# A change to a kernel

A Trainium2 kernel in raw Bass. Each change is traced through the code before it is run; then its result is given, and at the end why.

## The inputs

From the reference program:

~~~python
D_MODEL = 1024
BATCH = 1
SEQ = 256
DEPTH = 1
GRID_W = 64
CTX_LEN = 256
N_Q_HEADS = 8
N_KV_HEADS = 2
HEAD_DIM = 64
GROUP = N_Q_HEADS // N_KV_HEADS
ATTN_DIM = N_Q_HEADS * HEAD_DIM
KV_DIM = N_KV_HEADS * HEAD_DIM
CONV_DIM = D_MODEL - ATTN_DIM
MIX_DIM = ATTN_DIM + CONV_DIM
CONV_K = 3
OFF_K = ATTN_DIM
OFF_V = OFF_K + KV_DIM
OFF_B = OFF_V + KV_DIM
OFF_C = OFF_B + CONV_DIM
OFF_U = OFF_C + CONV_DIM
MIX_IN_DIM = OFF_U + CONV_DIM
D_FF = 2816
N_MOD = 9
ROPE_THETA = 10000.0
Q_BLOCK = 128
ATTN_SCALE = HEAD_DIM ** -0.5
EPS = 1e-6
A_GROUPS = 4
A_GROUP_DIM = 128
A_WIDTH = A_GROUPS * A_GROUP_DIM
CHUNK = 128
N_HEADS = 4
HEAD_DIM_2 = 128
B_WIDTH = N_HEADS * HEAD_DIM_2
KV_LATENT = 256
ROT_DIM = HEAD_DIM_2 // 4
IDX_HEADS = 4
IDX_DIM = 64
IDX_ROT = IDX_DIM // 4
TOPK_MAX = 256
ROPE_THETA_2 = 500000.0
N_BRANCHES = 2
PEER_HEADS = 8
PEER_KEY_DIM = 256
PEER_HALF = PEER_KEY_DIM // 2
N_KEYS = 128
N_EXPERTS = N_KEYS * N_KEYS
PEER_TOPK = 16
PEER_BLOCK = 128
def setup_inputs(seed=0):
    out = dict(first_inputs(seed))
    for name, value in second_inputs(seed + 1).items():
        if name != "x":
            out[name + "_2"] = value
    return out
def setup_inputs(seed=0):
    import zlib
    import numpy as np
    out = dict(_drawn_inputs(seed))
    spreads = {}
    factors = {'norm_ffn1': 3.909,
     'q_norm': 5.591,
     'k_norm': 5.942,
     'attn_out_norm': 3.184,
     'conv_out_norm': 3.26,
     'norm_ffn2': 3.898,
     'norm1_g_2': 2.845,
     'v_norm_g_2': 26.821,
     'v_norm_b_2': 25.757,
     'kv_norm_g_2': 8.0,
     'q_norm_g_2': 8.0,
     'k_norm_g_2': 8.0,
     'norm2_g_2': 37.784,
     'spatial_b_2': 3.754}
    for name, (base, spread) in spreads.items():
        noise = np.random.default_rng([zlib.crc32(name.encode()), seed]).standard_normal(out[name].shape)
        drawn = base * np.exp(spread * noise) if base else spread * noise
        out[name] = __import__('jax').numpy.asarray(drawn.astype(out[name].dtype))
    for name, factor in factors.items():
        out[name] = (out[name] * factor).astype(out[name].dtype)
    return out
~~~

## The kernel

This version passes the check below. Parts that the changes do not touch are left out, as marked.

~~~python
from contextlib import ExitStack
import numpy as np
import concourse.bass as bass
from concourse import mybir
F32 = mybir.dt.float32
U32 = mybir.dt.uint32
I32 = mybir.dt.int32
ALU = mybir.AluOpType
ACT = mybir.ActivationFunctionType
AX = mybir.AxisListType.X
EPS = 1e-6
BIG = 1e30
NS = 8
NSP = 4
AHEAD = 3
FR = mybir.dt.float32r
CV = {}
CVN = 0
for _n, _w in [("c2", 16), ("b_ada", 72), ("g_ffn1", 8), ("g_mix", 8), ("g_ffn2", 8), ("g_fin", 8),
               ("g_n1", 8), ("g_n2", 8), ("qn", 1), ("kn", 1), ("conv", 12), ("aon", 4), ("con", 4),
               ("kvn", 2), ("qn2", 1), ("kn2", 1)]:
    CV[_n] = (CVN, CVN + _w)
    CVN += _w
KC = {}
KCN = 0
# ... lines 26 to 29 left out
class Queue:
    def __init__(self, sem):
        self.sem, self.count, self.items, self.seen = sem, 0, [], {}
    def wait(self, *tokens):
        for t in tokens:
            if t is None:
                continue
            if isinstance(t, list):
                self.wait(*t)
                continue
            sem, value = t
            if self.seen.get(sem.name, 0) >= value:
                continue
            self.seen[sem.name] = value
            self.items.append(lambda e, s=sem, v=value: e.wait_ge(s, v))
    def do(self, fn, *tokens):
        self.wait(*tokens)
        self.count += 1
        self.items.append(lambda e: fn(e).then_inc(self.sem, 1))
        return (self.sem, self.count)
    def quiet(self, fn, *tokens):
        self.wait(*tokens)
        self.items.append(fn)
    def dma(self, dst, src, sem, *tokens):
        self.wait(*tokens)
        self.items.append(lambda e: e.dma_start(dst, src).then_inc(sem, 16))
    def run(self, eng):
        for f in self.items:
            f(eng)
def program(nc, T, out, dbg=None):
    ctx = ExitStack()
    with ctx:
        def sb(name, shape, dt=F32):
            return ctx.enter_context(nc.sbuf_tensor(name, shape, dt))
        def sem(name):
            return ctx.enter_context(nc.semaphore(name))
        pe, dv, ac, po, sp = (Queue(sem("q_" + n)) for n in ("pe", "dve", "act", "pool", "sp"))
        psum = [ctx.enter_context(nc.psum_tensor(f"ps{i}", [128, 512], F32)) for i in range(8)]
        ring = sb("ring", [128, NS, 1024])
        with ExitStack() as once:
            WR, HR, AR = (once.enter_context(nc.sbuf_tensor(n, [128, w], FR))
                          for n, w in (("WR", 8192), ("HR", 8192), ("AR", 11264)))
        WF, HF, AA = (sb(n, [128, w]) for n, w in (("WF", 8192), ("HF", 8192), ("AF", 11264)))
        WS = WR[:, :].rearrange("p (s h c) -> p s h c", s=NSP, h=2)
        Hs = HR[:, :].rearrange("p (h k t) -> p h k t", h=2, k=8)
        XT = sb("XT", [128, 8, 512])
        AB = sb("AB", [128, 6144])
        F = sb("F", [128, 3, 512])
# ... lines 78 to 81 left out
        M = sb("M", [128, 72, 2])
# ... lines 83 to 88 left out
        def C(n):
            return cv[:, CV[n][0]:CV[n][1]]
        def K(n):
            return kc[:, KC[n][0]:KC[n][1]]
        free = {i: None for i in range(8)}
        turn = [0, [0, 1, 2, 3, 4, 5]]
        held = set()
        def bank():
            while True:
                b = turn[1][turn[0] % len(turn[1])]
                turn[0] += 1
                if b not in held:
                    return b
        s_w = [sem(f"w{i}") for i in range(NS)]
        s_hi, s_lo = sem("s_hi"), sem("s_lo")
        raw_free = []
        ws_free = []
        hooks = []
        def fetch(src, n_cols, *first):
            n = len(raw_free)
            dst = ring[:, n % NS, 0:n_cols]
            sp.dma(dst, src, s_w[n % NS], raw_free[n - NS] if n >= NS else None, *first)
            raw_free.append(None)
            return dst, (s_w[n % NS], 16 * (n // NS + 1)), n
        def load(src, nk, nc_):
            dst, t, n = fetch(src, nk * nc_)
            return dst.rearrange("p (k c) -> p k c", k=nk), t, n
        def load_split(src, nk, nc_):
            cols = nk * nc_
            dst, (ws, wv), n = fetch(src, cols)
            m = len(hooks)
            hook = ([], [])
            hooks.append(hook)
            ac.items.append(lambda e: [f(e) for f in hook[0]])
            dv.items.append(lambda e: [f(e) for f in hook[1]])
            at = hooks[max(0, m - AHEAD)]
            hi, lo = WS[:, m % NSP, 0, 0:cols], WS[:, m % NSP, 1, 0:cols]
            gone = ws_free[m - NSP] if m >= NSP else None
            at[0].append(lambda e: e.wait_ge(ws, wv))
            if gone:
                at[0].append(lambda e: e.wait_ge(*gone))
            at[0].append(lambda e: e.copy(hi, dst).then_inc(s_hi, 1))
            at[1].append(lambda e: e.wait_ge(s_hi, m + 1))
            at[1].append(lambda e: e.tensor_tensor(lo, dst, hi.bitcast(F32), ALU.subtract).then_inc(s_lo, 1))
            raw_free[n] = (s_lo, m + 1)
            ws_free.append(None)
            return [v.rearrange("p (k c) -> p k c", k=nk) for v in (hi, lo)], (s_lo, m + 1), m
        def mm3(o, l, r, first, last, *tokens, mark=False):
            for i, (a, b_) in enumerate(((0, 0), (0, 1), (1, 0))):
                f = (lambda e, i=i, a=a, b_=b_: e.matmul(o, l[a], r[b_], start=(first and i == 0),
                                                        stop=(last and i == 2)))
                if (last or mark) and i == 2:
                    return pe.do(f, *tokens)
                pe.quiet(f, *tokens)
        def group(o, pairs, *tokens):
            n = len(pairs)
            for i, (l, r) in enumerate(pairs):
                f = (lambda e, l=l, r=r, i=i: e.matmul(o, l, r, start=(i == 0), stop=(i == n - 1)))
                if i == n - 1:
                    t = pe.do(f, *tokens)
                else:
                    pe.quiet(f, *tokens)
            return t
        def group3(o, ls, rs, *tokens):
            n = len(ls)
            for i in range(n):
                t = mm3(o, ls[i], rs[i], i == 0, i == n - 1, *tokens)
            return t
        def parts(dst, src, *tokens):
            t = dv.do(lambda e: e.tensor_copy(dst[0], src), *tokens)
            return dv.do(lambda e: e.tensor_tensor(dst[1], src, dst[0].bitcast(F32), ALU.subtract), t)
        def Hp(k, a, b_):
            return (Hs[:, 0, k, a:b_], Hs[:, 1, k, a:b_])
        s_c = sem("s_c")
        ncst = [0]
        def const(dst, src):
            sp.dma(dst, src, s_c)
            ncst[0] += 16
        s_x = [sem("s_x0"), sem("s_x1")]
        s_sb = sem("s_sb")
        const(cv[:, :], T["cvec"])
        const(K("ones"), T["kcst"][:, KC["ones"][0]:KC["ones"][1]])
        c_in = (s_c, 32)
        sbc = AB[:, 0:2048].rearrange("p (s k) -> p s k", s=2)
        junk = AB[:, 2048:3072]
        for i, n in enumerate(("c", "cctx")):
            sp.dma(sbc[:, i, :], T[n].partition_broadcast(128), s_sb)
        x_in = [(s_x[0], 16), (s_x[1], 16)]
        s_c2 = sem("s_c2")
        s_c3 = sem("s_c3")
        k_in = (s_c3, 32)
        def const_rest():
            sp.dma(kc[:, 0:KC["ones"][0]], T["kcst"][:, 0:KC["ones"][0]], s_c3)
            sp.dma(kc[:, KC["ones"][1]:KCN], T["kcst"][:, KC["ones"][1]:KCN], s_c3)
            for i, n in enumerate(("vg", "vb", "bs")):
                sp.dma(bc[:, i, :], T[n].partition_broadcast(128), s_c2)
            sp.dma(wsp, T["wsp"], s_c2)
            sp.dma(posi, T["pos"].partition_broadcast(128), s_c2)
        bc = AB[:, 4096:5632].rearrange("p (i c) -> p i c", i=3)
        wsp = AB[:, 5632:6144]
        posi = AB[:, 3328:3584].bitcast(I32)
        c2_in = (s_c2, 80)
        t_sc = ac.do(lambda e: e.activation(sc2[:, :], C("c2"), ACT.Silu), c_in)
        t_sb = ac.do(lambda e: e.activation(AB[:, 0:2048], AB[:, 0:2048], ACT.Silu), (s_sb, 32))
        scv = sc2[:, :].rearrange("p (k s) -> p k s", k=8)
        m_tok = {}
        ada = [2 * 8]
        BA = C("b_ada")
        def ada_dve(idx, j):
            i = 8 * idx + j
            n = 2 if idx < 5 else 1
            dst, tw, s_ = fetch(T["w_adaT"][i], 1024)
            for q in range(n):
                o = dst if q == n - 1 else junk
                t = dv.do(lambda e, q=q, o=o: e.tensor_tensor_reduce(
                    o, dst, sbc[:, q, :], 1.0, 0.0, ALU.mult, ALU.add, Mr[:, i, q:q + 1]), tw, t_sb,
                    t_junk[0] if o is junk else None)
                if o is junk:
                    t_junk[0] = t
            raw_free[s_] = t
            return t
        def ada_tiles(n):
            for _ in range(n):
                i = ada[0]
                if i == 72:
                    return
                ada[0] += 1
                idx, j = divmod(i, 8)
                t = ada_dve(idx, j)
                if j == 7:
                    n_ = 2 if idx < 5 else 1
                    bb = BA[:, 8 * idx:8 * idx + 8].unsqueeze(2).broadcast_to([128, 8, n_])
                    m_tok[idx] = tok_ada[0] = dv.do(lambda e, idx=idx, n_=n_, bb=bb: e.tensor_tensor(
                        M[:, 8 * idx:8 * idx + 8, 0:n_], Mr[:, 8 * idx:8 * idx + 8, 0:n_], bb, ALU.add), t, c_in)
        tok_ada = [None]
        t_junk = [None]
        def ada_pe(j):
            b = 3 + j
            for q, idx in enumerate((1, 0)):
                w, tw, s_ = load(T["w_ada"][8 * idx + j], 8, 128)
                raw_free[s_] = t = group(psum[b][:, 2 * q:2 * q + 2],
                                         [(w[:, k, :], scv[:, k, :]) for k in range(8)], tw, t_sc, free[b])
            return t
        def ada_add(j, t):
            b = 3 + j
            for q, idx in enumerate((1, 0)):
                free[b] = dv.do(lambda e, q=q, idx=idx: e.tensor_scalar(
                    M[:, 8 * idx + j, :], psum[b][:, 2 * q:2 * q + 2], BA[:, 8 * idx + j:8 * idx + j + 1], None,
                    ALU.add), t, c_in)
            return free[b]
        def ada_pair(j):
            for idx in (1, 0):
                t = ada_dve(idx, j)
                t = dv.do(lambda e, idx=idx: e.tensor_scalar(
                    M[:, 8 * idx + j, :], Mr[:, 8 * idx + j, :], BA[:, 8 * idx + j:8 * idx + j + 1], None,
                    ALU.add), t, c_in)
            return t
# ... lines 246 to 249 left out
        def half(n, N):
            w = N // 256
            while True:
                n[0] += n[0] % w
                q = n[0] % 4
                n[0] += w
                if n is nR or not kept.intersection(range(q, q + w)):
                    return q, w
        class Squares:
            def __init__(self, N, n, lhs="ones"):
                self.N, self.n, self.lhs, self.i = N, n, lhs, 0
            def add(self, src, tok_, scale=1.0, via=None, gone=None):
                N = self.N
# ... lines 263 to 268 left out
                elif self.i == self.n - 1:
# ... lines 270 to 276 left out
                    self.last = (q, w, via, ta)
                else:
                    if via is None:
                        q, w = half(nsq, N)
                        via, gone = sqf[:, 256 * q:256 * (q + w)], sqt[q:q + w]
                    else:
                        q = None
                    ta = ac.do(lambda e: e.activation(via, src, ACT.Square, scale=scale), tok_, gone, c_in)
                    self.ta = po.do(lambda e: e.tensor_tensor(self.sum, self.sum, via, ALU.add), ta, self.ta)
                    if q is not None:
                        sqt[q:q + w] = [self.ta] * w
                self.i += 1
                return self.ta
            def flush(self):
                self.b = b = bank()
                kw = None if self.lhs == "ones" else k_in
                one = self.n == 1
                f = lambda e: e.matmul(psum[b][:, 0:self.N], K(self.lhs), self.sum, start=True, stop=one)
# ... lines 295 to 302 left out
            def root(self, inv, mul=None):
                assert self.i == self.n
                self.flush()
                q, w = half(nR, self.N)
                r = Rf[:, 256 * q:256 * (q + w)]
                src = psum[self.b][:, 0:self.N]
                if mul is None:
                    t1 = dv.do(lambda e: e.tensor_scalar(r, src, inv, EPS, ALU.mult, ALU.add), self.t)
                    free[self.b] = t1
                else:
                    t1 = dv.do(lambda e: e.scalar_tensor_tensor(out=r, in0=src, scalar=inv, in1=mul[0],
                                                                op0=ALU.mult, op1=ALU.mult), self.t, mul[1])
                    free[self.b] = t1
                    t1 = dv.do(lambda e: e.tensor_scalar(r, r, EPS, None, ALU.add), t1)
                t2 = dv.do(lambda e: e.reciprocal(r, r), t1)
                t3 = ac.do(lambda e: e.activation(r, r, ACT.Sqrt), t2)
                return r, t3
        def rms(srcs, N, inv, toks, lhs="ones"):
            a = Squares(N, len(srcs), lhs)
            for s, t in zip(srcs, toks):
                a.add(s, t)
            return a.root(inv)
        ft = [None, None, None]
        nf = [0]
        def shifted(k, f, ns, td, sh, *ws):
            for s in range(ns):
                c_ = slice(256 * s, 256 * s + 256)
                hi, lo = Hp(k, 256 * s, 256 * s + 256)
                th = ac.do(lambda e, s=s, c_=c_, hi=hi: e.activation(
                    hi, F[:, f, c_], ACT.Identity, bias=sh[:, s:s + 1]), td[s], *ws)
                t = dv.do(lambda e, s=s, c_=c_, hi=hi, lo=lo: e.scalar_tensor_tensor(
                    out=lo, in0=F[:, f, c_], scalar=sh[:, s:s + 1], in1=hi.bitcast(F32), op0=ALU.add,
                    op1=ALU.subtract), th)
            return t
        def modulated(gain, ishift, N, toks, ht_free, root=None):
            for i in (ishift, ishift + 1):
                while i not in m_tok:
                    ada_tiles(1)
            ns = N // 256
            sh, scl = M[:, 8 * ishift:8 * ishift + 8, :], M[:, 8 * ishift + 8:8 * ishift + 16, :]
            tc = dv.do(lambda e: e.scalar_tensor_tensor(
                out=co[:, :, 0:ns], in0=scl[:, :, 0:ns], scalar=1.0,
                in1=C(gain).unsqueeze(2).broadcast_to([128, 8, ns]), op0=ALU.add, op1=ALU.mult),
                m_tok[ishift + 1], m_tok[ishift], c_in)
            r, tr = root() if root else rms([XT[:, k, 0:N] for k in range(8)], N, 1.0 / 1024, toks)
            done, late = [], None
            def rest(k, f, td):
                done.append(shifted(k, f, ns, td, sh[:, k, :], ht_free))
                ft[f] = done[-1]
            for k in range(8):
                f = nf[0] % 3
                nf[0] += 1
                td = []
                for s in range(ns):
                    a = slice(256 * s, 256 * s + 256)
                    td.append(dv.do(lambda e, k=k, s=s, a=a, f=f: e.scalar_tensor_tensor(
                        out=F[:, f, a], in0=XT[:, k, a], scalar=co[:, k, s:s + 1], in1=r[:, a],
                        op0=ALU.mult, op1=ALU.mult), tc, tr, toks[k], ft[f]))
                if late:
                    rest(*late)
                late = (k, f, td)
            rest(*late)
            return done
        def scaled(gain, srcs, N, toks, rr, dst, *ws):
            r, tr = rr
            return [dv.do(lambda e, k=k: e.scalar_tensor_tensor(
                out=dst(k), in0=srcs[k], scalar=C(gain)[:, k:k + 1], in1=r, op0=ALU.mult, op1=ALU.mult),
                tr, toks[k], *ws) for k in range(len(srcs))]
        def plain(gain, srcs, N, toks, inv, dst, *ws, lhs="ones"):
            return scaled(gain, srcs, N, toks, rms(srcs, N, inv, toks, lhs), dst, *ws)
        def scaled_parts(gain, srcs, N, toks, rr, dst, *ws):
            r, tr = rr
            done = []
            for k in range(len(srcs)):
                f = nf[0] % 3
                nf[0] += 1
                td = dv.do(lambda e, k=k, f=f: e.scalar_tensor_tensor(
                    out=F[:, f, 0:N], in0=srcs[k], scalar=C(gain)[:, k:k + 1], in1=r, op0=ALU.mult,
                    op1=ALU.mult), tr, toks[k], ft[f])
                done.append(parts(dst(k), F[:, f, 0:N], td, *ws))
                ft[f] = done[-1]
            return done
        def project(wsrc, rhs, N, toks, *ws):
            b = bank()
            nk = len(rhs)
            at = 0
            while at < nk:
                n = min(8, nk - at)
                (wh, wl), tw, m = load_split(wsrc[:, at * 128:(at + n) * 128], n, 128)
                for k in range(n):
                    i = at + k
                    t = mm3(psum[b][:, 0:N], (wh[:, k, :], wl[:, k, :]), rhs[i], i == 0, i == nk - 1,
                            tw, free[b], toks[i], *ws, mark=(k == n - 1))
                ws_free[m] = t
                at += n
            return b, t
        sgt = [None, None]
        def ffn(win, wout, N, gain, im, toks, act_free, ht_free, more=(0, 0), root=None, after=None):
            h = root if isinstance(root, list) else modulated(gain, im, N, toks, ht_free, root)
            rounds = [range(0, 22)] if N == 256 else [range(0, 11), range(11, 22)]
            nj = len(rounds[0])
            Ar = AR[:, :].rearrange("p (h k t) -> p h k t", h=2, k=nj)
            tm, new = None, [None] * 8
            for rn, js in enumerate(rounds):
                at = []
                for i, j in enumerate(js):
                    b1, t1 = project(T[win][j], [Hp(k, 0, N) for k in range(8)], N, h)
                    ada_tiles(more[0] + (more[0] > 0 and i == 5))
                    b2, t2 = project(T[win][22 + j], [Hp(k, 0, N) for k in range(8)], N, h)
                    q = j % 2
                    ta = ac.do(lambda e, q=q, b1=b1: e.activation(sg[:, q, 0:N], psum[b1][:, 0:N], ACT.Silu),
                               t1, sgt[q])
                    free[b1] = ta
                    td = dv.do(lambda e, q=q, b2=b2: e.tensor_tensor(
                        sg[:, q, 0:N], sg[:, q, 0:N], psum[b2][:, 0:N], ALU.mult), ta, t2)
                    free[b2] = td
                    sgt[q] = td = parts((Ar[:, 0, i, :], Ar[:, 1, i, :]), sg[:, q, 0:N], td, act_free)
                    at.append(td)
                while im + 2 not in m_tok:
                    ada_tiles(1)
                if tm is None:
                    ns = N // 256
                    tm = dv.do(lambda e: e.tensor_scalar(
                        m2h[:, :, 0:ns], M[:, 8 * im + 16:8 * im + 24, 0:ns], 0.5, None, ALU.mult), m_tok[im + 2])
                for d in range(8):
                    b, t = project(T[wout][d][:, 128 * js[0]:128 * js[0] + 128 * nj],
                                   [(Ar[:, 0, k, :], Ar[:, 1, k, :]) for k in range(nj)], N, at)
                    for s in range(N // 256):
                        a = slice(256 * s, 256 * s + 256)
                        td = dv.do(lambda e, d=d, s=s, a=a, b=b: e.scalar_tensor_tensor(
                            out=XT[:, d, a], in0=psum[b][:, a], scalar=m2h[:, d, s:s + 1], in1=XT[:, d, a],
                            op0=ALU.mult, op1=ALU.add), t, tm, new[d])
                    free[b] = td
                    new[d] = td
                    ada_tiles(more[1])
                    if after and rn == len(rounds) - 1:
                        after(d, td)
                act_free = t
            return new, t
        def copy_out(eng, dst, b, src, *tokens):
            if eng is ac:
                t = ac.do(lambda e: e.copy(dst, src), *tokens)
            else:
                t = dv.do(lambda e: e.tensor_copy(dst, src), *tokens)
            free[b] = t
            return t
        dumps = []
        def dump(name, ap, *toks):
            if dbg is not None and name in dbg:
                dumps.append((dbg[name], ap))
                s = sem("dbg_" + name)
                po.dma(dbg[name], ap, s, *toks)
                for q_ in (dv, ac):
                    q_.wait((s, 16))
        acc = []
        tp = [ada_pe(0)]
        for k in range(0, 8, 4):
            sp.dma(XT[:, k:k + 4, :], T["xT"][:, k:k + 4, :], s_x[k // 4])
        td5 = ada_pair(5)
        tp.append(ada_pe(1))
        a = Squares(512, 8)
        for k in range(8):
            f = k % 3
            ta = a.add(XT[:, k, :], x_in[k // 4], via=F[:, f, :], gone=ft[f])
            ft[f] = ta if k else None
        h1 = [None] * 8
        pend_ = []
        def first_h(j, tm):
            t = dv.do(lambda e: e.scalar_tensor_tensor(
                out=co[:, j, :], in0=M[:, 8 + j, :], scalar=1.0, in1=C("g_ffn1")[:, j:j + 1].broadcast_to([128, 2]),
                op0=ALU.add, op1=ALU.mult), tm)
            f = nf[0] % 3
            nf[0] += 1
            td = []
            for s in range(2):
                c_ = slice(256 * s, 256 * s + 256)
                td.append(dv.do(lambda e, s=s, c_=c_: e.scalar_tensor_tensor(
                    out=F[:, f, c_], in0=XT[:, j, c_], scalar=co[:, j, s:s + 1], in1=r1_[:, c_],
                    op0=ALU.mult, op1=ALU.mult), t, tr1, ft[f]))
            if pend_:
                last_h(*pend_.pop())
            pend_.append((j, f, td))
        def last_h(j, f, td):
            h1[j] = ft[f] = shifted(j, f, 2, td, M[:, j, :])
        td6 = ada_pair(6)
        r1_, tr1 = a.root(1.0 / 1024)
        tp.append(ada_pe(2))
        first_h(5, td5)
        first_h(6, td6)
        first_h(0, ada_add(0, tp[0]))
        td7 = ada_pair(7)
        tp += [ada_pe(j) for j in range(3, 5)]
        first_h(1, ada_add(1, tp[1]))
        first_h(7, td7)
        for j in range(2, 5):
            first_h(j, ada_add(j, tp[j]))
        last_h(*pend_.pop())
        const_rest()
        def follow(N, n_acc=1):
            def f(d, td):
                if d == 0:
                    acc[:] = [Squares(N, 8) for _ in range(n_acc)]
                acc[0].add(XT[:, d, 0:N], td)
                if n_acc == 2:
                    acc[1].add(XT[:, d, 0:N], td, scale=C("g_fin")[:, d:d + 1])
            return f
        x, t_pe = ffn("f1i", "f1o", 512, "g_ffn1", 0, [x_in] * 8, None, None, more=(1, 2), root=h1,
                      after=follow(512))
        assert ada[0] == 72
        dump("x1", XT[:, :, :], x)
        h = modulated("g_mix", 3, 512, x, t_pe, root=lambda: acc[0].root(1.0 / 1024))
        todo = []
        def fill(n=1):
            for _ in range(n):
                if todo:
                    todo.pop(0)()
        def together(*gens, each=1):
            gens = list(gens)
            while gens:
                for g in list(gens):
                    try:
                        next(g)
                    except StopIteration:
                        gens.remove(g)
                fill(each)
        turn[1] = [0, 1, 2, 3, 4, 5, 6, 7]
        qT = AA[:, 0:1024].rearrange("p (j t) -> p j t", j=4)
        kT = AA[:, 1024:2048].rearrange("p (j t) -> p j t", j=2)
        vN = AA[:, 2048:2560].rearrange("p (j d) -> p j d", j=4)
        gb = AA[:, 2560:3584].rearrange("p (j t) -> p j t", j=4)
        gc = AA[:, 3584:4608].rearrange("p (j t) -> p j t", j=4)
        pz = AA[:, 4608:4608 + 4 * 258].rearrange("p (j t) -> p j t", j=4)
        cs = AA[:, 5640:6664].rearrange("p (j t) -> p j t", j=4)
        aT = AA[:, 6664:7688].rearrange("p (j t) -> p j t", j=4)
        tmp_at = [AA[:, 7688:8200].rearrange("p (j t) -> p j t", j=2)]
        Pb = AA[:, 8200:10248].rearrange("p (j s) -> p j s", j=4)
        PT = AB[:, 0:2048].rearrange("p (j k q) -> p j k q", j=2, k=2 * 2)
        def MX(k):
            return Hp(k, 256, 512)
        aa_free = t_pe
        tok = {}
        H256 = [Hp(k, 0, 256) for k in range(8)]
        H512 = [Hp(k, 0, 512) for k in range(8)]
        def natural(src, dst, ntok, h):
            (wh, wl), tw, m = load_split(src, 8, 128)
            b = bank()
            for i in range(ntok):
                t = group3(psum[b][:, 128 * i:128 * i + 128],
                           [Hp(k, 128 * i, 128 * i + 128) for k in range(8)],
                           [(wh[:, k, :], wl[:, k, :]) for k in range(8)], tw, free[b], h)
            ws_free[m] = t
            return b, t
        for j in range(4):
            b, t = project(T["mi"][j], H256, 256, h)
            tok["q", j] = copy_out(ac, qT[:, j, :], b, psum[b][:, 0:256], t, aa_free)
        for j in range(2):
            b, t = project(T["mi"][4 + j], H512, 512, h)
            tok["k", j] = copy_out(ac, kT[:, j, :], b, psum[b][:, :], t, aa_free)
        b, t = natural(T["mi"][6], None, 4, h)
        tok["v"] = copy_out(ac, vN.rearrange("p j d -> p (j d)"), b, psum[b][:, :], t, aa_free)
        hx_free = t
        tz = po.do(lambda e: e.memset(AA[:, 4608:4608 + 4 * 258], 0.0), aa_free)
        def conv_tile(j, which):
            def f():
                b, t = project(T["mi"][7 + j + 4 * which], H256, 256, h)
                tok["ht"] = t
                if which == 0:
                    tok["gb", j] = copy_out(ac, gb[:, j, :], b, psum[b][:, 0:256], t, aa_free)
                elif which == 1:
                    tok["gc", j] = copy_out(ac, gc[:, j, :], b, psum[b][:, 0:256], t, aa_free)
                else:
                    free[b] = tok["p", j] = dv.do(lambda e: e.tensor_tensor(
                        pz[:, j, 1:257], gc[:, j, :], psum[b][:, 0:256], ALU.mult), t, tok["gc", j], tz)
            return f
        for j in range(4):
            for which in (1, 2, 0):
                todo.append(conv_tile(j, which))
        def rope(dst, src, tin, perm, cos, sin, ti, *ws):
            b = bank()
            tmp = tmp_at[0]
            tp = pe.do(lambda e: e.matmul(psum[b][:, 0:256], K(perm), src, start=True, stop=True), tin, free[b], k_in)
            t1 = dv.do(lambda e: e.tensor_tensor(tmp[:, ti, :], psum[b][:, 0:256], sin, ALU.mult), tp, *ws)
            free[b] = t1
            t2 = dv.do(lambda e: e.tensor_tensor(dst, src, cos, ALU.mult), tp, t1)
            return dv.do(lambda e: e.tensor_tensor(dst, dst, tmp[:, ti, :], ALU.add), t2)
        def head_norm(key, X, gain, N, inv, lhs, rot, ti):
            a = Squares(N, 1, lhs)
            a.add(X, tok[key])
            yield
            rr = a.root(inv)
            yield
            (t,) = scaled(gain, [X], N, [tok[key]], rr, lambda k: X)
            yield
            X_ = X[:, 0:256]
            tok[key] = rope(X_, X_, t, *rot, ti)
# ... lines 598 to 602 left out
        def softmax_rows(Sap, Pap, n, scale, *toks):
            c = 4 * (n % 8)
            m, nm, su, ri = (small[:, c + i:c + i + 1] for i in range(4))
            t1 = dv.do(lambda e: e.reduce_max(m, Sap, AX), *toks)
            t2 = dv.do(lambda e: e.tensor_scalar(nm, m, -scale, None, ALU.mult), t1)
            t3 = ac.do(lambda e: e.activation(Pap, Sap, ACT.Exp, bias=nm, scale=scale, accum_out=su), t2, *toks)
            t4 = dv.do(lambda e: e.reciprocal(ri, su), t3)
            t5 = dv.do(lambda e: e.tensor_scalar(Pap, Pap, ri, None, ALU.mult), t4)
            return t5, t3
        p_use = [None] * 4
        pt_use = [tok_ada[0], tok_ada[0]]
        n_sm = [0]
        def attention(heads, score, nk, P_, PT_, values, finish):
            items = [(hd, i) for hd in heads for i in range(2)]
            state = {}
            def front(n):
                hd, i = items[n]
                q = n_sm[0] % 4
                state[n] = (q, score(hd, i, P_[:, q, :], n_sm[0], p_use[q]))
                n_sm[0] += 1
            def back(n):
                hd, i = items[n]
                q, tp = state[n]
                b = bank()
                for k in range(nk):
                    t = pe.do(lambda e, k=k: e.transpose(
                        psum[b][:, 128 * k:128 * k + 128], P_[:, q, 128 * k:128 * k + 128], K("ident")),
                        tp, free[b])
                p_use[q] = t
                state["c", hd, i] = copy_out(
                    ac, PT_[:, hd % 2, :, 128 * i:128 * i + 128], b,
                    psum[b][:, 0:128 * nk].rearrange("p (k q) -> p k q", k=nk), t, pt_use[hd % 2])
            def pv(hd):
                pt_use[hd % 2] = values(hd, [state["c", hd, 0], state["c", hd, 1]])
                finish(hd, pt_use[hd % 2])
            N_ = len(items)
            for n in range(N_ + 3):
# ... lines 640 to 643 left out
                if n >= 4 and n % 2 == 0:
                    pv(items[n - 4][0])
                if n == N_ + 2 and N_ % 2 == 0:
                    pass
                yield
        def score1(hd, i, P_, n, pu):
            o, j, kv = 64 * (hd % 2), hd // 2, hd // 4
            b = bank()
            t = pe.do(lambda e: e.matmul(
                psum[b][:, :], qT[o:o + 64, j, 128 * i:128 * i + 128], kT[o:o + 64, kv, :],
                start=True, stop=True), tok["q", j], tok["k", kv], free[b])
            tp, rd = softmax_rows(psum[b][:, :], P_, n, 0.125, t, pu, aa_free)
            free[b] = rd
            return tp
        bo = [None]
        def values1(hd, ts):
            o, kv = 64 * (hd % 2), hd // 4
            if hd % 2 == 0:
                bo[0] = bank()
                held.add(bo[0])
            b = bo[0]
            return group(psum[b][o:o + 64, 0:256],
                         [(vN[:, k, 64 * kv:64 * kv + 64], PT[:, hd % 2, k, :]) for k in range(4)],
                         ts, tok["v"], free[b])
        def finish1(hd, t):
            if hd % 2:
                b = bo[0]
                held.discard(b)
                tok["a", hd // 2] = copy_out(ac, aT[:, hd // 2, :], b, psum[b][:, 0:256], t)
# ... lines 673 to 676 left out
        def conv(j):
            t = dv.do(lambda e: e.tensor_scalar(cs[:, j, :], pz[:, j, 0:256], cvw[:, 3 * j:3 * j + 1], None,
                                                ALU.mult), tok["p", j])
            yield
            for i in (1, 2):
                t = dv.do(lambda e, i=i: e.scalar_tensor_tensor(
                    out=cs[:, j, :], in0=pz[:, j, i:i + 256], scalar=cvw[:, 3 * j + i:3 * j + i + 1],
                    in1=cs[:, j, :], op0=ALU.mult, op1=ALU.add), t)
            yield
            tok["c", j] = dv.do(lambda e: e.tensor_tensor(cs[:, j, :], cs[:, j, :], gb[:, j, :], ALU.mult),
                                t, tok["gb", j])
        fill(3)
        def convs():
            for j in range(4):
                while ("gb", j) not in tok:
                    fill(1)
                yield from conv(j)
# ... lines 694 to 746 left out
        P2 = AA[:, 7816:8840].rearrange("p (i s) -> p i s", i=4)
        PT2 = AB[:, 0:1024].rearrange("p (j k q) -> p j k q", j=2, k=2)
        rt = AB[:, 2048:3328].rearrange("p (j t) -> p j t", j=5)
        ang = AB[:, 3584:3840]
        posf = AB[:, 3840:4096]
        gt = sgx = XT[:, :, 256:512]
        ya_p = [(Hs[:, 0, k, 256:512], Hs[:, 1, k, 256:512]) for k in range(4)]
# ... lines 754 to 756 left out
        TWO_PI = 2 * np.pi
# ... lines 758 to 760 left out
        MAGIC = 12582912.0
        PI_ = 3.1415925
        def tables():
            t0 = dv.do(lambda e: e.tensor_copy(posf, posi), c2_in)
            for i, inv in enumerate(("inv3", "inv2")):
# ... lines 766 to 776 left out
                t3 = dv.do(lambda e, cn=cn, nn=nn: e.tensor_tensor(cn, cn, nn, ALU.subtract), t3)
                t3 = dv.do(lambda e, cn=cn: e.tensor_scalar(cn, cn, -PI_, PI_, ALU.max, ALU.min), t3)
                t4 = dv.do(lambda e, sn=sn: e.tensor_scalar(sn, ang, -PI_, PI_, ALU.max, ALU.min), t1)
                t0 = tok["rt", o] = ac.do(lambda e, o=o: e.activation(
                    rt[:, o:o + 2, :], rt[:, o:o + 2, :], ACT.Sin), t3, t4)
                yield
        def proj2(key, n, dst, func=None):
            def f():
                b, t = project(T["w2"][n], H256, 256, h)
                tok["ht"] = t
                if func is None:
                    tok[key] = copy_out(ac, dst, b, psum[b][:, 0:256], t, aa_free)
                else:
                    tok[key] = free[b] = ac.do(lambda e: e.activation(dst, psum[b][:, 0:256], func), t, aa_free,
                                               nx[7])
            return f
        def vtile(j):
            def f():
                b, t = natural(T["w2"][9 + j], None, 2, h)
                tok["ht"] = t
                tok["vA", j] = free[b] = ac.do(lambda e: e.activation(
                    vA[:, :, 128 * j:128 * j + 128], psum[b][:, 0:256].rearrange("p (c d) -> p c d", c=2),
                    ACT.Gelu_apprx_tanh), t, aa_free)
            return f
# ... lines 801 to 806 left out
        proj2("ki", 2, ki)()
        wp, tw, m = load_split(T["w2w"], 8, 4)
        b = bank()
        for i in range(2):
            t = group3(psum[b][:, 4 * i:4 * i + 4], [Hp(k, 128 * i, 128 * i + 128) for k in range(8)],
                       [(wp[0][:, k, :], wp[1][:, k, :]) for k in range(8)], tw, free[b], h)
        ws_free[m] = t
        tok["wi"] = free[b] = dv.do(lambda e, b=b: e.tensor_scalar(
            wi.rearrange("p t h -> p (t h)"), psum[b][:, 0:8], 0.5, None, ALU.mult), t, aa_free)
        def rope2(key, X, perm, o, ti):
            yield
            tok[key] = rope(X, X, tok[key], perm, rt[:, o + 1, :], rt[:, o, :], ti, tok["rt", o], aa_free)
# ... lines 819 to 822 left out
        def choose(i):
            t = None
            for hd in range(4):
                o = 64 * (hd % 2)
                b = bank()
                tp = pe.do(lambda e, b=b, o=o, hd=hd: e.matmul(
                    psum[b][:, 0:256], qi[o:o + 64, hd // 2, 128 * i:128 * i + 128], ki[o:o + 64, :],
                    start=True, stop=True), tok["qi", hd // 2], tok["ki"], free[b])
                ta = free[b] = ac.do(lambda e, b=b, hd=hd: e.activation(
                    relu[:, i, :], psum[b][:, 0:256], ACT.Relu, scale=0.125), tp, t)
                if hd == 0:
                    t = dv.do(lambda e: e.tensor_scalar(scr[:, i, :], relu[:, i, :], wi[:, i, 0:1], None,
                                                        ALU.mult), ta, tok["wi"])
                else:
                    t = dv.do(lambda e, hd=hd: e.scalar_tensor_tensor(
                        out=scr[:, i, :], in0=relu[:, i, :], scalar=wi[:, i, hd:hd + 1], in1=scr[:, i, :],
# ... lines 839 to 843 left out
            for r in range(8):
                t = dv.do(lambda e, r=r, src=src: e.max(mx[:, i, 8 * r:8 * r + 8], src), t)
                if r < 7:
                    t = dv.do(lambda e, r=r, src=src: e.match_replace(
# ... lines 848 to 864 left out
        def keys():
# ... lines 866 to 874 left out
            c1 = scaled("kvn", cks, 256, [tok["ck", j] for j in range(2)], rr, lambda k: cks[k])
            wk_, tw, s = load(T["wuk"][0], 2, 128)
            wv_, tw2, s2 = load(T["wuv"][0], 2, 128)
            yield
            b = bank()
            raw_free[s] = t = group(psum[b][:, 0:256], [(wk_[:, k, :], cks[k]) for k in range(2)], tw, free[b], c1)
            tok["k2"] = copy_out(ac, k2, b, psum[b][:, 0:256], t, aa_free)
            b = bank()
            for i in range(2):
                t = group(psum[b][:, 128 * i:128 * i + 128],
                          [(ck[:, k, 128 * i:128 * i + 128], wv_[:, k, :]) for k in range(2)], tw2, free[b], c1)
            raw_free[s2] = t
            tok["v2"] = copy_out(ac, v2.rearrange("p j d -> p (j d)"), b, psum[b][:, 0:256], t, aa_free)
            yield
            yield from head_norm2("k2", k2, "kn2", 0)
        def head_norm2(key, X, gain, ti):
            while key not in tok:
                fill(1)
            a = Squares(256, 1)
            a.add(X, tok[key])
            yield
            rr = a.root(1.0 / 128)
            yield
            (t,) = scaled(gain, [X], 256, [tok[key]], rr, lambda k: X)
            yield
            tok[key] = rope(X, X, t, "perm2", rt[:, 1, :], rt[:, 0, :], ti, tok["rt", 0])
# ... lines 901 to 906 left out
        def score2(hd, i, P_, n, pu):
            b = bank()
            t = pe.do(lambda e: e.matmul(psum[b][:, 0:256], q2[:, hd, 128 * i:128 * i + 128], k2,
                                         start=True, stop=True), tok["q2", hd], tok["k2"], free[b])
            t = free[b] = dv.do(lambda e: e.scalar_tensor_tensor(
                out=P_, in0=psum[b][:, 0:256], scalar=S2, in1=sel[:, i, :], op0=ALU.mult, op1=ALU.min),
                t, tok["sel", i], pu, aa_free)
            return softmax_rows(P_, P_, n, 1.0, t)[0]
        def values2(hd, ts):
            bo[0] = b = bank()
            return group(psum[b][:, 0:256], [(v2[:, k, :], PT2[:, hd % 2, k, :]) for k in range(2)],
                         ts, tok["v2"], free[b])
        def finish2(hd, t):
            b = bo[0]
            tok["yb", hd] = free[b] = parts(yb_p[hd], psum[b][:, 0:256], t, nx)
        tw_ = po.do(lambda e: e.affine_select(
            wsp.rearrange("p (g t) -> p g t", g=4), wsp.rearrange("p (g t) -> p g t", g=4),
            [[0, 4], [1, 128]], ALU.is_ge, 0.0, base=0, channel_multiplier=-1), c2_in)
        def gated(c):
            while ("u", 3) not in tok:
                fill(1)
            s_ = st[:, 8 * c:8 * c + 8]
            bn = mx[:, c, 8:14]
            v = vA[:, c, :]
            t = dv.do(lambda e: e.bn_stats(bn, v), [tok["vA", j] for j in range(4)], tok["sel", 0], tok["sel", 1])
            t = dv.do(lambda e: e.bn_aggr(s_[:, 0:2], bn), t)
            t = dv.do(lambda e: e.tensor_scalar(s_[:, 2:3], s_[:, 1:2], EPS, None, ALU.add), t)
            t = dv.do(lambda e: e.reciprocal(s_[:, 3:4], s_[:, 2:3]), t)
            t = ac.do(lambda e: e.activation(s_[:, 4:5], s_[:, 3:4], ACT.Sqrt), t)
            yield
            t = dv.do(lambda e: e.tensor_scalar(v, v, s_[:, 0:1], s_[:, 4:5], ALU.subtract, ALU.mult), t)
            t = dv.do(lambda e: e.tensor_tensor(v, v, bc[:, 0, :], ALU.mult), t, c2_in)
            t = dv.do(lambda e: e.tensor_tensor(v, v, bc[:, 1, :], ALU.add), t)
            yield
            b = bank()
            for g in range(4):
                tp = pe.do(lambda e, g=g: e.matmul(
                    psum[b][:, 128 * g:128 * g + 128], vA[:, c, 128 * g:128 * g + 128],
                    wsp[:, 128 * g:128 * g + 128], start=True, stop=True), t, tw_, free[b])
            t = free[b] = dv.do(lambda e: e.tensor_tensor(sg[:, c, :], psum[b][:, :], bc[:, 2, :], ALU.add), tp,
                                sgt[0], sgt[1])
            yield
# ... lines 949 to 960 left out
        mgp = AR[:, 0:4096].rearrange("p (h j t) -> p h j t", h=2, j=8)
        tm = []
        for d in range(8):
            b1, t1 = project(T["wa"][d], ya_p, 256, tya)
# ... lines 965 to 973 left out
            ft[f] = t1 = parts((mgp[:, 0, d, :], mgp[:, 1, d, :]), F[:, f, 0:256], t1, tyb, tya[0], pt_use)
            tm.append(t1)
        x2 = []
        fol = follow(256)
        for d in range(8):
            b, t = project(T["wo"][d], [(mgp[:, 0, k, :], mgp[:, 1, k, :]) for k in range(8)], 256, tm)
            free[b] = td = dv.do(lambda e, d=d, b=b: e.tensor_tensor(
                XT[:, d, 0:256], XT[:, d, 0:256], psum[b][:, 0:256], ALU.add), t, x)
# ... lines 982 to 986 left out
        skw = XT[:, :, 256:512].rearrange("p k (a n) -> p k a n", a=2)
        s_k = sem("s_k")
        sp.dma(skw, T["sk"], s_k, tm)
        hN = AA[:, 0:2048].rearrange("p (t d) -> p t d", t=2)
        yN = AA[:, 2048:4096].rearrange("p (t d) -> p t d", t=2)
# ... lines 992 to 996 left out
        for k in range(8):
# ... lines 998 to 1000 left out
            hf.append(t)
            h.append(parts(H256[k], hF[:, k, :], t, ht_used, tm))
        turn[1] = [0, 1, 2, 3]
        turn[0] = 0
        def turned(dst, srcs, toks, t_, half):
            def f():
                b = bank()
                for k in range(4):
                    kk = 4 * half + k
                    t = pe.do(lambda e, k=k, kk=kk: e.transpose(
                        psum[b][:, 128 * k:128 * k + 128], srcs[kk][:, 128 * t_:128 * t_ + 128], K("ident")),
                        toks[kk], free[b])
                tok["n", dst is hN, t_, half] = copy_out(
                    ac, dst[:, t_, 512 * half:512 * half + 512], b, psum[b][:, :], t, wo_done)
            return f
        hFs = [hF[:, k, :] for k in range(8)]
        qp = AB[:, 0:4096].rearrange("p (j t) -> p j t", j=16)
        idx = AB[:, 4096:4352].bitcast(U32).rearrange("p (a b) -> p a b", a=2)
        gate = AB[:, 4352:4608].rearrange("p (a b) -> p a b", a=2)
        av = AB[:, 4608:4864].rearrange("p (a b) -> p a b", a=2)
        D = F[:, :, :].rearrange("p a b -> p (a b)")[:, 0:1024].rearrange("p (s c) -> p s c", s=8)
        at = [8192]
        def take(*shape, dt=F32):
            n = int(np.prod(shape))
            a = AA[:, at[0]:at[0] + n]
            at[0] += n
            assert at[0] <= 11264
            if dt is not F32:
                a = a.bitcast(dt)
            return a.rearrange("p (a b) -> p a b", a=shape[0]) if len(shape) == 2 else a
# ... lines 1031 to 1046 left out
        def queries(hd):
            for j in (2 * hd, 2 * hd + 1):
                b, t = project(T["wq"][j], H256, 256, h)
                tok["qp", j] = copy_out(ac, qp[:, j, :], b, psum[b][:, 0:256], t, ties, c2_in, tya[0])
            tok["wq"] = t
# ... lines 1052 to 1097 left out
            tok["idx", t_, hd] = dv.do(lambda e: e.tensor_copy(idx[:, t_, 16 * hd:16 * hd + 16], isel[:, 0, :]), t)
# ... lines 1099 to 1106 left out
        def run(g):
            for _ in g:
                pass
# ... lines 1110 to 1124 left out
        def more_work():
            while work:
                try:
                    next(work[0])
                    return
                except StopIteration:
                    work.pop(0)
# ... lines 1132 to 1135 left out
        NE = len(gbuf)
        gbuf += [(ring[:, i, :], "wq") for i in range(NS)]
        gbuf += [(r_[:, 1024 * i:1024 * i + 1024], "wq") for r_, n in ((WF, 8), (HF, 4)) for i in range(n)]
        NB = len(gbuf)
# ... lines 1140 to 1142 left out
        def gather(tab, t_, k):
            n = order.pop(0)
            buf, start = gbuf[n]
            cnt, before = g_use.get(n, (0, None))
            po.wait(tok["wq_all"] if start == "wq" else start, before, tok["idx", t_, k // 16])
            po.items.append(lambda e: e.indirect_dma_start(
                buf, None, T[tab], bass.IndirectOffsetOnAxis(ap=idx[:, t_, k:k + 1], axis=0)
            ).then_inc(s_g[n], 16))
            g_use[n] = (cnt + 1, "due")
            return buf, (s_g[n], 16 * (cnt + 1)), n
        def let_go(n, t):
            g_use[n] = (g_use[n][0], t)
            order.append(n)
# ... lines 1156 to 1181 left out
        def finish(t_, t):
            ab = 6 - 2 * t_
            for half_ in range(2):
                a = slice(512 * half_, 512 * half_ + 512)
                t1 = dv.do(lambda e, a=a, half_=half_: e.tensor_tensor(
                    yN[:, t_, a], yN[:, t_, a], psum[ab + half_][:, :], ALU.add), t, tok["n", False, t_, half_])
                sp.dma(out[128 * t_:128 * t_ + 128, a], yN[:, t_, a], s_out, t1)
# ... lines 1189 to 1214 left out
        dump("gate", gate, tg[1, 7])
        sp.wait((s_out, 64))
        block = ctx.enter_context(nc.Block())
        @block.tensor
        def _(e):
            pe.run(e)
        @block.vector
        def _(e):
            dv.run(e)
        @block.scalar
        def _(e):
            ac.run(e)
        @block.gpsimd
        def _(e):
            po.run(e)
        @block.sync
        def _(e):
            sp.run(e)
# ... lines 1233 to 1235 left out
    def put(n, a):
        k[:, KC[n][0]:KC[n][1]] = a
# ... lines 1238 to 1277 left out
def tiles(w, nc=128):
    kk, n = w.shape
    return np.ascontiguousarray(
        w.reshape(kk // 128, 128, n // nc, nc).transpose(2, 1, 0, 3).reshape(n // nc, 128, -1))
def layout(i):
    def cols(v):
        v = np.asarray(v)
        return v.reshape(-1, 128).T
# ... lines 1286 to 1292 left out
    vec = {
# ... lines 1294 to 1296 left out
        "qn": np.tile(i["q_norm"][0], 2)[:, None], "kn": np.tile(i["k_norm"][0], 2)[:, None],
# ... lines 1298 to 1309 left out
        "w_adaT": i["w_ada"][0].T.reshape(72, 128, 1024), "c": i["c"][0], "cctx": i["c_ctx"], "f1i": tiles(i["w_ffn1_in"][0]), "f1o": tiles(i["w_ffn1_out"][0]),
# ... lines 1311 to 1319 left out
DBG = {}
def kernel(**inputs):
# ... lines 1322 to 1325 left out
    arrays, T = {}, {}
    for name, a in lay.items():
        a = np.ascontiguousarray(a)
        arrays[f"in_{name}"] = a
        T[name] = nc.dram_tensor(f"in_{name}", a.shape, mybir.dt.from_np(a.dtype), kind="ExternalInput").ap()
    out = nc.dram_tensor("out_0", (256, 1024), F32, kind="ExternalOutput").ap()
    dbg = {n: nc.dram_tensor("dbg_" + n, s, d, kind="ExternalOutput").ap() for n, (s, d) in DBG.items()}
# ... lines 1333 to 1336 left out
~~~

## The check

Each version is built for the chip and then run in the instruction-level simulator with its race detector on. The run must end, and the outputs must be finite and agree with the reference within bounds. A version can fail by a data race, a semaphore race, a deadlock, NaN or inf, wrong values, a read of memory that it has not written, or a refusal by the build. The simulator fills memory that was never written with NaN and refuses most reads of bytes that still belong to an earlier tile.

## Change 1, to the kernel above

~~~diff
--- before.py
+++ after.py
@@ -113,15 +113,18 @@
         def load(src, nk, nc_):
             dst, t, n = fetch(src, nk * nc_)
             return dst.rearrange("p (k c) -> p k c", k=nk), t, n
+        before = ([], [])
+        def hook_here(hook):
+            ac.items.append(lambda e: [f(e) for f in hook[0]])
+            dv.items.append(lambda e: [f(e) for f in hook[1]])
         def load_split(src, nk, nc_):
             cols = nk * nc_
             dst, (ws, wv), n = fetch(src, cols)
             m = len(hooks)
             hook = ([], [])
             hooks.append(hook)
-            ac.items.append(lambda e: [f(e) for f in hook[0]])
-            dv.items.append(lambda e: [f(e) for f in hook[1]])
-            at = hooks[max(0, m - AHEAD)]
+            hook_here(hook)
+            at = hooks[m - AHEAD] if m >= AHEAD else before
             hi, lo = WS[:, m % NSP, 0, 0:cols], WS[:, m % NSP, 1, 0:cols]
             gone = ws_free[m - NSP] if m >= NSP else None
             at[0].append(lambda e: e.wait_ge(ws, wv))
@@ -180,8 +183,9 @@
         def const_rest():
             sp.dma(kc[:, 0:KC["ones"][0]], T["kcst"][:, 0:KC["ones"][0]], s_c3)
             sp.dma(kc[:, KC["ones"][1]:KCN], T["kcst"][:, KC["ones"][1]:KCN], s_c3)
+        def const_last(*ws):
             for i, n in enumerate(("vg", "vb", "bs")):
-                sp.dma(bc[:, i, :], T[n].partition_broadcast(128), s_c2)
+                sp.dma(bc[:, i, :], T[n].partition_broadcast(128), s_c2, *ws)
             sp.dma(wsp, T["wsp"], s_c2)
             sp.dma(posi, T["pos"].partition_broadcast(128), s_c2)
         bc = AB[:, 4096:5632].rearrange("p (i c) -> p i c", i=3)
@@ -197,7 +201,14 @@
         def ada_dve(idx, j):
             i = 8 * idx + j
             n = 2 if idx < 5 else 1
-            dst, tw, s_ = fetch(T["w_adaT"][i], 1024)
+            if idx < 2:
+                dst, tw, s_ = fetch(T["w_adaT"][i], 1024)
+            else:
+                s_ = na[0] % 3
+                dst = AB[:, 3072 + 1024 * s_:4096 + 1024 * s_]
+                po.dma(dst, T["w_adaT"][i], s_a[s_], a_use[s_])
+                tw = (s_a[s_], 16 * (na[0] // 3 + 1))
+                na[0] += 1
             for q in range(n):
                 o = dst if q == n - 1 else junk
                 t = dv.do(lambda e, q=q, o=o: e.tensor_tensor_reduce(
@@ -205,8 +216,14 @@
                     t_junk[0] if o is junk else None)
                 if o is junk:
                     t_junk[0] = t
-            raw_free[s_] = t
+            if idx < 2:
+                raw_free[s_] = t
+            else:
+                a_use[s_] = t
             return t
+        s_a = [sem(f"a{i}") for i in range(3)]
+        a_use = [None] * 3
+        na = [0]
         def ada_tiles(n):
             for _ in range(n):
                 i = ada[0]
@@ -427,6 +444,7 @@
                 for d in range(8):
                     b, t = project(T[wout][d][:, 128 * js[0]:128 * js[0] + 128 * nj],
                                    [(Ar[:, 0, k, :], Ar[:, 1, k, :]) for k in range(nj)], N, at)
+                    ada_tiles(more[1])
                     for s in range(N // 256):
                         a = slice(256 * s, 256 * s + 256)
                         td = dv.do(lambda e, d=d, s=s, a=a, b=b: e.scalar_tensor_tensor(
@@ -434,7 +452,6 @@
                             op0=ALU.mult, op1=ALU.add), t, tm, new[d])
                     free[b] = td
                     new[d] = td
-                    ada_tiles(more[1])
                     if after and rn == len(rounds) - 1:
                         after(d, td)
                 act_free = t
@@ -456,9 +473,9 @@
                     q_.wait((s, 16))
         acc = []
         tp = [ada_pe(0)]
+        td5 = ada_pair(5)
         for k in range(0, 8, 4):
             sp.dma(XT[:, k:k + 4, :], T["xT"][:, k:k + 4, :], s_x[k // 4])
-        td5 = ada_pair(5)
         tp.append(ada_pe(1))
         a = Squares(512, 8)
         for k in range(8):
@@ -485,16 +502,14 @@
         def last_h(j, f, td):
             h1[j] = ft[f] = shifted(j, f, 2, td, M[:, j, :])
         td6 = ada_pair(6)
+        td7 = ada_pair(7)
         r1_, tr1 = a.root(1.0 / 1024)
-        tp.append(ada_pe(2))
-        first_h(5, td5)
-        first_h(6, td6)
-        first_h(0, ada_add(0, tp[0]))
-        td7 = ada_pair(7)
-        tp += [ada_pe(j) for j in range(3, 5)]
-        first_h(1, ada_add(1, tp[1]))
-        first_h(7, td7)
-        for j in range(2, 5):
+        tp += [ada_pe(j) for j in range(2, 5)]
+        for j, tm in ((5, td5), (6, td6), (7, td7)):
+            first_h(j, tm)
+        for j in range(5):
+            if j == 4:
+                hook_here(before)
             first_h(j, ada_add(j, tp[j]))
         last_h(*pend_.pop())
         const_rest()
@@ -509,6 +524,7 @@
         x, t_pe = ffn("f1i", "f1o", 512, "g_ffn1", 0, [x_in] * 8, None, None, more=(1, 2), root=h1,
                       after=follow(512))
         assert ada[0] == 72
+        const_last(tok_ada[0])
         dump("x1", XT[:, :, :], x)
         h = modulated("g_mix", 3, 512, x, t_pe, root=lambda: acc[0].root(1.0 / 1024))
         todo = []
~~~

### Trace

1. The diff, hunk by hunk.
 - (a) `load_split`: splits 0 to 2 go to a new hook `before`. Split m >= 3 still goes to `hooks[m - AHEAD]`. Touches WS, ring, `s_hi`, `s_lo`.
 - (b) `const_rest` keeps the two `kcst` loads. The five `s_c2` loads into AB move to `const_last(*ws)`.
 - (c) `ada_dve`: tiles with idx >= 2 leave the ring for three slots AB[3072:6144], loaded on the Pool queue with semaphores `s_a[0..2]` and guard `a_use`.
 - (d) `ffn`: `ada_tiles(more[1])` moves ahead of the XT update of the same d.
 - (e) `ada_pair(5)` is called before the XT loads.
 - (f) `ada_pair(7)` moves up, the `first_h` calls are regrouped, and `hook_here(before)` comes at j == 4.
 - (g) `const_last(tok_ada[0])` is called after `ffn`.

2. Hunks (e) and (f), ring numbering. Each `ada_pe` or `ada_pair` fetches two tiles: pe(0) n=0,1; pair(5) 2,3; pe(1) 4,5; pair(6) 6,7; pair(7) 8,9; pe(2) 10,11; pe(3) 12,13; pe(4) 14,15. Fetch 8 waits `raw_free[0]`, a PE token from pe(0). Fetch 10 waits `raw_free[2]`, a DVE token of pair(5). Fetch 14 waits `raw_free[6]`, pair(6). All of these come earlier in their queues. Moving the XT load changes only SP order, and `x_in` still names both semaphores. These places close.

3. PSUM in (f). `ada_pe(j)` uses bank 3+j, so banks 3 to 7. `a.root` takes the first `bank()`, which is 0 from `turn`. The FFN later meets banks 3, 4, 5 through `free[b]`, which `ada_add` sets. No shared bank is left unguarded. The inside of `flush` is partly left out and was not altered.

4. Hunk (a): can `before` stall? It sits on ACT and DVE ahead of `first_h(4)`. Split 0 is fetch n=16, slot 0, value 16*(16//8+1) = 48. It waits `raw_free[8]`, set by the first DVE tile of pair(7). Split 1 waits `raw_free[9]`, and split 2 waits `raw_free[10]`, pe(2). All are queued ahead of `before`, and pe(2) needs nothing from `first_h`. Between these fetches and the earlier ones SP has only the two unguarded `kcst` loads. Split 3 goes to `hooks[0]`, n=19, waiting `raw_free[11]`. WS slots 0 to 3 are fresh for m < 4. This closes.

5. Hunk (c), bytes and order. Slot s is AB columns 3072+1024s to 4096+1024s; the last ends at 6144, the width of AB. `sbc` (0:2048) and `junk` (2048:3072) lie below. The k-th tile waits `(s_a[s_], 16 * (na[0] // 3 + 1))`: tiles 0, 1, 2 wait 16, tile 3 waits 32 on slot 0. Its DMA waits `a_use[0]`, the DVE token of tile 0's last instruction, which itself waited for the 16. So only one DMA per semaphore is in flight, as the Trainium skill's DMA page asks. The lists `s_a`, `a_use`, `na` are made before the first idx >= 2 call, since `ada_pair` and the PE tiles use idx 0 and 1 only. This closes.

6. Hunk (c), the Pool queue as part of a cycle. In round 1, Pool holds, for d = 1 to 6: two ada DMAs for d, then the Squares add for d. That add waits the ACT square, which waits `td` of d on DVE. DVE holds ada(d), then td(d), then ada(d+1). ada(d+1) waits a Pool DMA behind the add of d, which needs td(d), earlier on DVE. No cycle here; (d) alone is consistent too.

7. Hunk (b), contents. Five DMAs still give `c2_in` its 80, and `k_in` still needs 32. The AB bytes 4096:6144 and 3328:3584 are overwritten only after `tok_ada[0]`, so the ada slots are finished by then. Data order closes, and the guard is on the first DMA of an in-order issuing queue.

8. Hunk (g): what must happen before `tok_ada[0]` is met, and does any of it need SP beyond that wait? Count tiles first. `ada` starts at 16. `more=(1, 2)` gives per round 11 + 1 (i == 5) = 12 in the first loop and 8*2 = 16 in the second: 28 per round, 56 in two rounds, 16 + 56 = 72. Tiles 70 and 71 therefore fall in round 1, d = 7, after `project` for d = 7. `tok_ada[0]` is the DVE add traced there.

9. Now count splits. Each round has 22 from `win`, and 8 `wout` projects of 11 blocks, each cut 8 + 3, so 16. A round is 38, the FFN is 76: m = 0 to 75. In round 1, d = 6 has splits 72, 73 and d = 7 has 74, 75. Since `at = hooks[m - AHEAD]` with AHEAD = 3, split 76 (the first `project(T["mi"][0], ...)`) puts its work into `hooks[73]`, split 77 into `hooks[74]`, split 78 into `hooks[75]`. All three hooks stand on DVE and ACT ahead of tiles 70 and 71.

10. What does `hooks[73]` wait for? On ACT: `e.wait_ge(ws, wv)` for split 76. Its fetch is n = 92, slot 4, value 16*(92//8+1) = 192. On DVE: `e.wait_ge(s_hi, m + 1)`, that is `s_hi` >= 77, incremented only by that ACT copy.

11. Where is fetch 92 on SP? `const_last(tok_ada[0])` is traced after `ffn` returns and before the `mi` projects. `modulated` fetches nothing, since the `m_tok` entries it asks for, 3 and 4, exist. So SP holds: fetch 91, then the wait of `tok_ada[0]`, the five `s_c2` DMAs, then fetch 92. `sp.dma(..., *ws)` puts `wait_ge` on SP itself, and SP runs `self.items` in order.

12. Could `seen` drop that wait? SP's earlier DVE tokens come from `ada_pair` tiles, with smaller counts, and `raw_free` of the FFN tiles names `s_lo`. The wait is emitted. Could another load raise `s_w[4]` to 192? Slot 4's previous fetch is n = 84, which reaches 176; only fetch 92 gives 192.

13. The cycle: SP waits for the DVE add after tile 71. DVE stands earlier, in `hooks[73]`, for `s_hi` >= 77. ACT stands in `hooks[73]` for `s_w[4]` >= 192. That increment comes from fetch 92, behind SP's wait. It needs no particular timing. Before the change, `const_rest` had no guard, so SP could run ahead.

14. Weighing. The ada slots, semaphores, banks and `before` hook close. The look-ahead of three splits crosses the end of the FFN, while SP is held by a token that lies beyond those look-ahead hooks on DVE. It is met on every schedule, and no earlier race was found. The forecast is a deadlock among SP, ACT and DVE near the end of the first FFN.

Verdict before the run: it deadlocks (chance of passing: 3 in 100).

### Result

The version deadlocked.

~~~text
DeadlockException: Deadlock detected!
simulate(): machine quiescent with 17 timeline(s) still parked — deadlock:
  core 0 I-11572: parked on SemWait { wait: SyncWait { sync_type: semaphore, id: 109, ant_name: Some("w4"), wait_mode: sem_ge_imm, wait_value: Some(192), wait_reg: None }, receive_overhead_ns: 4 }
  core 0 I-13365: parked on SemWait { wait: SyncWait { sync_type: semaphore, id: 102, ant_name: Some("q_act"), wait_mode: sem_ge_imm, wait_value: Some(55), wait_reg: None }, receive_overhead_ns: 8 }
  core 0 I-15694: parked on SemWait { wait: SyncWait { sync_type: semaphore, id: 101, ant_name: Some("q_dve"), wait_mode: sem_ge_imm, wait_value: Some(255), wait_reg: None }, receive_overhead_ns: 0 }
  core 0 I-1870: parked on SemWait { wait: SyncWait { sync_type: semaphore, id: 103, ant_name: Some("q_pool"), wait_mode: sem_ge_imm, wait_value: Some(12), wait_reg: None }, receive_overhead_ns: 12 }
  core 0 I-8228: parked on SemWait { wait: SyncWait { sync_type: semaphore, id: 113, ant_name: Some("s_hi"), wait_mode: sem_ge_imm, wait_value: Some(77), wait_reg: None }, receive_overhead_ns: 7 }
[cut]
~~~

## Trying a fix

Step 13 found this cycle. The uncut lines show `w4` >= 192 (ACT, split 76) and `s_hi` >= 77 (DVE); `q_dve` >= 255 is likely SP's wait for `tok_ada[0]`. The cure takes that guard off SP; Pool already waits for later DVE work.

~~~diff
--- before.py
+++ after.py
@@ -186,7 +186,7 @@
         def const_last(*ws):
             for i, n in enumerate(("vg", "vb", "bs")):
-                sp.dma(bc[:, i, :], T[n].partition_broadcast(128), s_c2, *ws)
-            sp.dma(wsp, T["wsp"], s_c2)
-            sp.dma(posi, T["pos"].partition_broadcast(128), s_c2)
+                po.dma(bc[:, i, :], T[n].partition_broadcast(128), s_c2, *ws)
+            po.dma(wsp, T["wsp"], s_c2)
+            po.dma(posi, T["pos"].partition_broadcast(128), s_c2)
         bc = AB[:, 4096:5632].rearrange("p (i c) -> p i c", i=3)
         wsp = AB[:, 5632:6144]
~~~

SP can now issue fetches 92 to 94, so `hooks[73]` to `hooks[75]` clear and DVE reaches tiles 70 and 71. Pool meets the guard after the loads of those tiles and the printed add for d = 6, none of which needs `const_last`. Five DMAs still give `s_c2` 80, and AB is still overwritten only after `tok_ada[0]`. The remaining risk is a race in change 1 that the deadlock hid, or a left-out line that uses AB early. Chance of passing: 85 in 100.

The patched version passed the check.

The run confirms that freeing SP lets the program end; the patched version was not run on a chip. The patch cures the fault and keeps the guard. The printed add for d = 6 waits, through ACT, for a `td` that DVE reaches after `hooks[73]` and before `tok_ada[0]`. What `add` queues for the last d is left out, so the Pool order there rests on lines that are not printed. It gives up some freedom on Pool: the `tz` memset now also stands behind the token.

## Why change 1 failed

The rule comes from the code: `run` works through each queue's `items` in order, so look-ahead work must not depend on a fetch that waits for a token given only after that work. Before the change the five loads carried no token and were issued ahead of the FFN's fetches, so they could not hold SP. On Pool no ring fetch is queued behind the same guard, since `fetch` issues on SP.

A chip would hang too (not run): the Trainium skill's page "Debugging Trainium Hangs" names an unsatisfiable set of semaphore waits as a usual cause.

The trace in hindsight. The forecast was right, by the real cause. Steps 9 to 13 decided it and hold; the message matched their split, slot and semaphore values. Step 3 and the Pool order of step 6 lean on partly left-out `flush` and `add`. The result bears out step 12: no other load raised `w4` to 192. The patched version, with the same ada slots and `before` hook, passed, which clears those places in the simulator.

To carry over. When a guarded DMA is put on a queue that also issues look-ahead fetches, list the hooks that the next few fetches feed, and check that the guard's token needs no work that stands behind those hooks, whether on its own queue or through another.
